# Hybrid attention and gated mixing block with squared-ReLU feed-forward layer

A Trainium2 kernel in raw Bass, and a series of changes to it. Each change is traced through the code, then its result is given.

Each engine runs its own instruction stream inside one `nc.Block()`, and semaphores are the only thing that orders the streams. Weights arrive by DMA in `w_raw` and `down_raw`. The scalar engine rounds each unit into `w_hi`, the vector engine writes the remainder into `w_lo`, and the tensor engine forms a `product` from three matmuls on those parts, with four ring slots guarded by `hi_made`, `lo_made` and `pe_done`. The feed-forward part runs four chunks of 22 items: eight up-projection units whose rectified and squared tiles go through `ff_act`, `s_raw`, `op_hi` and `op_lo`, then seven block products of two halves each. PSUM banks of the rotating products are copied into or combined with `sum1`, `sum2`, `sum4` and `sum6`, and `taken` tells the tensor engine when a bank can be written again.

## The inputs

The reference program's inputs, by name, type and shape:

~~~text
x: float32 [1, 512, 1024]
positions: int32 [1, 512]
w_in: float32 [1, 1024, 5632]
ln_v_gain: float32 [1, 1024]
ln_v_bias: float32 [1, 1024]
w_spatial: float32 [1, 8, 128, 128]
b_spatial: float32 [1, 8, 128]
sinks: float32 [1, 16]
w_a: float32 [1, 1024, 1024]
w_b: float32 [1, 1024, 1024]
w_o: float32 [1, 1024, 1024]
norm_mix_pre: float32 [1, 1024]
norm_mix_post: float32 [1, 1024]
w_ff_in: float32 [1, 1024, 4096]
w_ff_out: float32 [1, 4096, 1024]
norm_ff_pre: float32 [1, 1024]
norm_ff_post: float32 [1, 1024]
~~~

## The kernel

This version passes the check below. Parts that the changes do not touch are left out, as marked.

~~~python
from contextlib import ExitStack
import numpy as np
import concourse.bass as bass
from concourse import mybir
F32 = mybir.dt.float32
F32R = mybir.dt.float32r
I32 = mybir.dt.int32
ACT = mybir.ActivationFunctionType
ALU = mybir.AluOpType
P = 128
D = 1024
S = 512
TT = S // P
KT = D // P
HD = 64
NQ = D // HD
NKV = NQ // 4
QPK = NQ // NKV
NH = NQ + 2 * NKV
ROT = HD // 4 // 2
GROUPS = 8
FF = 4 * D
IN_W = 3 * D + 2 * NKV * HD + 2 * D
EPS = 1e-6
SCRATCH = 1024
ROOT_MEAN = D ** -0.5
NEG = -1e30
WARM_UP = 40
SLOTS = 4
UNIT = KT * P
COL = 512
C_U, C_V, C_Q = 0, D, 2 * D
C_KV = C_Q + D
C_GATES = C_KV + 2 * NKV * HD
U_QKV = 0
U_SIDE = U_QKV + 12
SIDE = 3 * KT
U_VSGU = U_SIDE + SIDE
U_WB = U_VSGU + 8
U_WA = U_WB + 8
U_WO = U_WA + 8
U_FF = U_WO + 8
CHUNKS = 4
FF_UNITS = FF // P // CHUNKS
PAIRS = FF_UNITS // 2
PRODUCTS = ["P1", "P5", "P6", "P7", "P4", "P3", "P2"]
ITEMS = FF_UNITS + 2 * len(PRODUCTS)
UNITS = U_FF + CHUNKS * ITEMS
LEFT = {"P1": 0, "P2": 1, "P4": 2, "P5": 3, "P6": 4, "P7": 5, "P3": 6}
ROTATING = ["P1", "P6", "P4", "P2"]
SUMS = ["T1a", "T1b", "T3a", "T2a", "T2b", "T3b", "T4a", "T4b"]
def item(c, n):
    return c * ITEMS + n
def product_item(c, name, h):
    return item(c, FF_UNITS + 2 * PRODUCTS.index(name) + h)
def up_slot(m):
    n = m % FF_UNITS
    return n if n < SLOTS else n % 2
def up_loads(m):
    return U_FF // SLOTS + sum(up_slot(x) == up_slot(m) for x in range(m + 1))
def ff_unit(m):
    return item(m // FF_UNITS, m % FF_UNITS)
def _pe_counts():
    unit_done, bank_done, n = {}, {}, 0
    def columns(first, units):
        nonlocal n
        for u in range(first, first + units):
            n += 1
            unit_done[u] = bank_done[u, 0] = n
# ... lines 70 to 109 left out
UNIT_DONE, BANK_DONE = _pe_counts()
BLOCK_COUNTS = SLOTS - 1 + TT
A_SIDE = 2 * TT
A_VSGU = A_SIDE + SIDE
A_WO = A_VSGU + 2 * TT
A_FF = A_WO + TT
V_KV = 0
V_WB = V_KV + TT
V_WA = V_WB + KT
V_WO = V_WA + KT
V_FF = V_WO + TT
Q_MIX = TT - 1
T_QK = TT
T_FF = T_QK + KT + NKV
SIDE_AHEAD = 4
STEPS = TT * NKV
SLOT_COUNT = STEPS + 2
SIDE_K_STEPS = (SIDE - SIDE_AHEAD) * KT
WO_ORDER = {
# ... lines 129 to 135 left out
def _before(kind, other):
    order = WO_ORDER["act"]
    return [sum(k == other for k, _ in order[:order.index((kind, t))]) for t in range(TT)]
SQX_BEFORE, SQ_BEFORE = _before("sq", "sqx"), _before("sqx", "sq")
def k_steps_until(slot):
    light, heavy, drain = 7, 10, 6
    if slot >= STEPS:
        return SIDE_K_STEPS - (SLOT_COUNT - 1 - slot) * drain
    return light * min(slot + 1, NKV) + heavy * max(slot + 1 - NKV, 0)
def side_finished(slot):
    before = k_steps_until(slot - 1) // KT if slot else 0
    return range(SIDE_AHEAD + before, SIDE_AHEAD + k_steps_until(slot) // KT)
def mix_groups_after(unit):
    return {3: [0, 1], 4: [2, 3], 5: [4, 5], 6: [6, 7]}.get(unit, [])
def _two_pi_parts():
    rest, parts = 2 * np.pi, []
    for low in (-9, -21, -33):
        part = np.floor(rest * 2.0 ** -low) * 2.0 ** low
        parts.append(float(part))
        rest -= part
    return parts + [float(np.float32(rest))]
TWO_PI = _two_pi_parts()
ROUND = 1.5 * 2.0 ** 23
PI32 = 3.1415925
INV_FREQ = [float(np.float32(500000.0 ** (-2 * i / (2 * ROT)))) for i in range(ROT)]
def hybrid_block(nc, x, positions, w_in, ln_v_gain, ln_v_bias, w_spatial, b_spatial, sinks, w_a, w_b,
# ... lines 162 to 165 left out
    def rows(w):
        return w[0].rearrange("(k p) n -> p k n", p=P)
    w_in_v, w_a_v, w_b_v, w_o_v = rows(w_in), rows(w_a), rows(w_b), rows(w_o)
    w_ff_in_v, w_ff_out_v = rows(w_ff_in), rows(w_ff_out)
    with ExitStack() as ctx:
        def sem(name):
            return ctx.enter_context(nc.semaphore(name))
        def keep(name, shape, dt=F32):
            return ctx.enter_context(nc.sbuf_tensor(name, shape, dt))
# ... lines 175 to 178 left out
        def group(stack, spec):
            return [stack.enter_context(nc.sbuf_tensor(n, s, d)) for n, s, d in spec]
# ... lines 181 to 184 left out
        ctx.enter_context(nc.sbuf_tensor("region_a", [P, 2 * KT * S], F32))
# ... lines 186 to 244 left out
        ctx.enter_context(nc.sbuf_tensor("region_b", [P, 26624], F32))
        acc = ctx.enter_context(nc.psum_tensor("acc", [P, 4, COL], F32))
        aux = ctx.enter_context(nc.psum_tensor("aux", [P, 4, COL], F32))
# ... lines 248 to 290 left out
        def right_raw(name, h):
            pairs = slice(2 * h, 2 * h + 2)
            if name in ("P5", "P6", "P4"):
                return t_raw[:, pairs]
            row, col = {"P1": (0, 0), "P7": (0, 1), "P2": (1, 0), "P3": (1, 1)}[name]
            return down_raw[:, pairs, row, col * COL:(col + 1) * COL]
        block = ctx.enter_context(nc.Block())
        def stationary(ring, j):
            return ring[:, j].rearrange("p (k n) -> p k n", k=KT)
        def moving(ring, j):
            return ring[:, j].rearrange("p (k n) -> p k n", n=COL)
        @block.sync
        def _(sp):
            def slot_free(u):
                sp.wait_ge(lo_made, u - SLOTS + 1)
            def load_columns(j, w, col):
                sp.dma_start(stationary(w_raw, j), w[:, 0:KT, col]).then_inc(w_loaded[j], 16)
            def load_rows(j, w, k, col):
                sp.dma_start(moving(w_raw, j), w[:, k:k + 2, col]).then_inc(w_loaded[j], 16)
            def load_x(t):
                sp.dma_start(x0[:, t], x_v[:, t]).then_inc(x_in[t], 16)
# ... lines 312 to 357 left out
            def load_up(m):
                c, n = divmod(m, FF_UNITS)
                if n >= SLOTS:
                    sp.wait_ge(lo_made, U_FF + ff_unit(m - 4 if n < 6 else m - 2) + 1)
                elif c == 0:
                    slot_free(U_FF + m)
                elif n < 2:
                    sp.wait_ge(lo_made, U_FF + ff_unit(c * FF_UNITS - 2 + n) + 1)
                else:
                    sp.wait_ge(lo_made, U_FF + product_item(c - 1, "P4", n - 2) + 1)
                load_columns(up_slot(m), w_ff_in_v, slice(m * P, (m + 1) * P))
            def load_down(c, j):
                if c:
                    sp.wait_ge(lo_made, U_FF + item(c, 0))
                elif j >= 2:
                    sp.wait_ge(turned, T_FF + TT)
                k = c * FF_UNITS + 2 * j
                sp.dma_start(down_raw[:, j], w_ff_out_v[:, k:k + 2, :]).then_inc(down_loaded[j], 16)
            for c in range(CHUNKS):
# ... lines 377 to 386 left out
                if c == 0:
                    sp.wait_ge(pe_done, UNIT_DONE[U_FF - 1])
                    sp.dma_start(g_ff_post[:], norm_ff_post[0:1, :].to_broadcast([P, D])).then_inc(g_ff_in, 16)
            for n, t in enumerate((2, 3)):
# ... lines 391 to 400 left out
            def after(ins):
                steps[0] += 1
                ins.then_inc(pool_step, 1)
                pool.wait_ge(pool_step, steps[0])
# ... lines 405 to 408 left out
            def power(norm, t, signal):
                nc.gpsimd.tensor_tensor(rstd[:, norm, t:t + 1], var_eps[:, norm, t:t + 1], neg_half[:],
                                        ALU.pow).then_inc(signal, 1)
            def inv_sqrt(mean, norm, t, signal):
                after(nc.gpsimd.tensor_scalar(var_eps[:, norm, t:t + 1], mean, EPS, None, ALU.add))
                power(norm, t, signal)
# ... lines 415 to 425 left out
            def part(pT, block):
                pattern, sign, op = ([[0, QPK], [-1, P]], 1, ALU.is_gt) if block == 0 else (
                    [[0, QPK], [1, P]], -1, ALU.is_ge)
                return nc.gpsimd.affine_select(out=pT[:, block].rearrange("p (h q) -> p h q", q=P),
                                               in_=pT[:, 1].rearrange("p (h q) -> p h q", q=P), compare_op=op,
                                               fill=0.0, base=0, pattern=pattern, channel_multiplier=sign)
# ... lines 432 to 445 left out
            def halves(part, norm, t, signal):
                after(nc.gpsimd.tensor_tensor(var_eps[:, norm, t:t + 1], ssq_eps[:, part // 4, t:t + 1],
                                              ssq[:, part + 1, t:t + 1], ALU.add))
                power(norm, t, signal)
            def first_half(part, counted):
                pool.wait_ge(ssq_act, counted)
                after(nc.gpsimd.tensor_scalar(ssq_eps[:, part // 4], ssq[:, part], EPS, None, ALU.add))
# ... lines 453 to 471 left out
        def _(act):
            def round_unit(j, loads, used):
                act.wait_ge(w_loaded[j], loads)
                if used is not None:
                    act.wait_ge(pe_done, used)
                nc.scalar.activation(w_hi[:, j], w_raw[:, j], ACT.Copy).then_inc(hi_made, 1)
            def hi_of(u):
                round_unit(u % SLOTS, 16 * (u // SLOTS + 1), UNIT_DONE[u - SLOTS] if u >= SLOTS else None)
            def hi_after(i, u, per=SLOTS):
                counts = UNIT_DONE[u + per] - UNIT_DONE[u]
                round_unit(u % SLOTS, i * (16 * per // SLOTS) + 16 * (u // SLOTS + 2), i * counts + UNIT_DONE[u])
            act.dma_start(pos_i[:], pos_v, allow_slow_non_contiguous=True).then_inc(consts_in, 16)
            act.dma_start(sink_b[:], sinks[0:1, :].to_broadcast([P, NQ])).then_inc(consts_in, 16)
            def turned_tile(t):
                p = 2 * (t % 2)
                return aux[:, p:p + 2].rearrange("p a (k s) -> p (a k) s", s=P)
            def turn_hi(base, t, hi):
                act.wait_ge(turned, base + t + 1)
                nc.scalar.activation(hi[:, :, t * P:(t + 1) * P], turned_tile(t), ACT.Copy).then_inc(turned_hi, 1)
            def square(t):
                act.wait_ge(x_in[t], 16)
                if t > 1:
                    act.wait_ge(ssq_act, t - 1)
                nc.scalar.activation(probs[:].rearrange("p h k -> p (h k)"), x0[:, t], ACT.Square, scale=ROOT_MEAN,
                                     accum_out=ssq[:, 0, t:t + 1]).then_inc(ssq_act, 1)
# ... lines 497 to 510 left out
            def q_out(b, t):
                act.wait_ge(pe_done, BANK_DONE[(b + 1) * SLOTS - 1, t])
                nc.scalar.activation(qk[:, t, b * 8:(b + 1) * 8, :], acc[:, t].rearrange("p (h d) -> p h d", d=HD),
                                     ACT.Copy, scale=HD ** -0.5).then_inc(acc_to_act, 1)
# ... lines 515 to 529 left out
            def side_out(n):
                act.wait_ge(pe_done, UNIT_DONE[U_SIDE + n])
                dst = gates[:, n] if n < 2 * KT else u_sb[:, n - 2 * KT]
                nc.scalar.activation(dst, acc[:, n % 2], ACT.Copy).then_inc(acc_to_act, 1)
                hi_of(U_SIDE + n + SLOTS)
            for n in range(SIDE_AHEAD):
# ... lines 536 to 576 left out
            for b in range(2):
# ... lines 578 to 594 left out
                for t in range(TT):
                    act.wait_ge(pe_done, BANK_DONE[U_VSGU + (b + 1) * SLOTS - 1, t])
                    nc.scalar.activation(v_sgu[:, t, b * COL:(b + 1) * COL], acc[:, t],
                                         ACT.Gelu_apprx_tanh).then_inc(acc_to_act, 1)
                hi_of(U_VSGU + (b + 2) * SLOTS - 1)
# ... lines 600 to 611 left out
            for j in range(SLOTS):
                if j == SLOTS - 1:
                    for t in range(TT):
                        act.wait_ge(pe_done, BANK_DONE[U_WO + SLOTS - 1, t])
                        nc.scalar.activation(mix[:, t, 0:COL], acc[:, t], ACT.Copy).then_inc(acc_to_act, 1)
                hi_of(U_WO + SLOTS + j)
            def mix_square(part, t, src, signal):
                if part:
                    act.wait_ge(*part)
                nc.scalar.activation(junk_wo[:, 0:src.shape[1]], src, ACT.Square, scale=ROOT_MEAN,
                                     accum_out=ssq[:, t[0], t[1]:t[1] + 1]).then_inc(signal, 1)
            act.wait_ge(wo_in, 32)
            for t in range(TT):
                act.wait_ge(acc_to_act, A_WO + t + 1)
                mix_square((ssq_act, Q_MIX + t), (1, t), mix[:, t, 0:COL], ssq_act)
            for kind, t in WO_ORDER["act"]:
                if kind == "sq":
                    act.wait_ge(pe_done, BANK_DONE[U_FF - 1, t])
                    if t:
                        act.wait_ge(ssq_x1, min(t, SQX_BEFORE[t]))
                    mix_square((ssq_act, Q_MIX + TT + t), (2, t), acc[:, t], ssq_act)
                elif kind == "sqx":
                    act.wait_ge(x1_made, t + 1)
                    act.wait_ge(ssq_act, Q_MIX + TT + SQ_BEFORE[t])
                    mix_square((ssq_x1, t) if t else None, (3, t), x1[:, t], ssq_x1)
                elif kind == "turn":
                    turn_hi(T_FF, t, actB_hi)
                else:
                    hi_of(U_FF + t)
            def hi_up(m):
                j = up_slot(m)
                act.wait_ge(w_loaded[j], 16 * up_loads(m))
                r = ff_unit(m)
                act.wait_ge(pe_done, UNIT_DONE[U_FF + r - SLOTS])
                nc.scalar.activation(w_hi[:, r % SLOTS], w_raw[:, j], ACT.Copy).then_inc(hi_made, 1)
            def hi_down(c, name, h):
                if name == "P1":
                    act.wait_ge(down_loaded[2 * h], 16 * (c + 1))
                    act.wait_ge(down_loaded[2 * h + 1], 16 * (c + 1))
                elif name in ("P5", "P6", "P7", "P4"):
                    made = {"P5": "T1", "P6": "T2", "P7": "T3", "P4": "T4"}[name] + "ab"[h]
                    act.wait_ge(t_made, c * len(SUMS) + SUMS.index(made) + 1)
                r = product_item(c, name, h)
                act.wait_ge(pe_done, UNIT_DONE[U_FF + r - SLOTS])
                nc.scalar.activation(moving(w_hi, r % SLOTS), right_raw(name, h), ACT.Copy).then_inc(hi_made, 1)
            def hi_ahead(r):
                c, n = divmod(r + SLOTS, ITEMS)
                if c == CHUNKS:
                    return
                if n < FF_UNITS:
                    hi_up(c * FF_UNITS + n)
                else:
                    k, h = divmod(n - FF_UNITS, 2)
                    hi_down(c, PRODUCTS[k], h)
            def ff_square(n, src, half, t):
                act.wait_ge(ff_ready, n + 1)
                if n:
                    act.wait_ge(ff_squared, n)
                nc.scalar.activation(ff_act[:, 0], src, ACT.Square, scale=ROOT_MEAN,
                                     accum_out=ssq[:, 4 + half, t:t + 1]).then_inc(ff_squared, 1)
            for c in range(CHUNKS):
                for n in range(FF_UNITS):
                    m, j = c * FF_UNITS + n, n // 2
                    act.wait_ge(pe_done, UNIT_DONE[U_FF + item(c, n)])
                    if m >= 4:
                        act.wait_ge(op_lo_made, 3 * ((m - 4) // 2 + 1))
                    bank = n % (4 if c == 0 else 2)
                    nc.scalar.activation(ff_act[:, m % 4], acc[:, bank], ACT.Relu).then_inc(relu_made, 1)
                    hi_ahead(item(c, n))
                    act.wait_ge(sq_made, m + 1)
                    if n % 2 == 0:
                        nc.scalar.activation(op_hi[:, j, 0], ff_act[:, m % 4, 0:2 * P],
                                             ACT.Copy).then_inc(op_hi_made, 1)
                    else:
                        nc.scalar.activation(op_hi[:, j, 1:3].rearrange("p a s -> p (a s)"), ff_act[:, m % 4],
                                             ACT.Copy).then_inc(op_hi_made, 1)
                        act.wait_ge(s_made, 4 * (c * PAIRS + j + 1))
                        nc.scalar.activation(op_hi[:, j, 3:7].rearrange("p a s -> p (a s)"),
                                             s_raw[:].rearrange("p a s -> p (a s)"),
                                             ACT.Copy).then_inc(op_hi_made, 1)
                for name in PRODUCTS:
                    hi_ahead(product_item(c, name, 0))
                    if c == 0 and name in ROTATING:
                        dst = {"P1": sum1, "P6": sum6, "P4": sum4, "P2": sum2}[name]
                        for p in range(2):
                            act.wait_ge(pe_done, BANK_DONE[U_FF + product_item(c, name, 1), p])
                            nc.scalar.activation(dst[:, p], acc[:, p], ACT.Copy).then_inc(taken, 1)
                    hi_ahead(product_item(c, name, 1))
                    if c == CHUNKS - 1 and name == "P3":
                        for p in range(2):
                            ff_square(p, sum6[:, p], 1, 2 + p)
                        for p in range(2):
                            ff_square(2 + p, sum4[:, p], 0, 2 + p)
            for p in range(2):
                ff_square(4 + p, sum1[:, p], 1, p)
            for p in range(2):
                ff_square(6 + p, sum2[:, p], 0, p)
        @block.vector
        def _(dve):
            steps = [0]
            def after(ins):
                steps[0] += 1
                ins.then_inc(dve_step, 1)
                dve.wait_ge(dve_step, steps[0])
            def lo_of(u, j):
                dve.wait_ge(hi_made, u + 1)
                nc.vector.tensor_tensor(w_lo[:, j], w_raw[:, j], w_hi[:, j].bitcast(F32),
                                        ALU.subtract).then_inc(lo_made, 1)
            def turned_tile(t):
                p = 2 * (t % 2)
                return aux[:, p:p + 2].rearrange("p a (k s) -> p (a k) s", s=P)
            def turn_lo(base, t, hi, lo):
                dve.wait_ge(turned_hi, base + t + 1)
                at = (slice(None), slice(None), slice(t * P, (t + 1) * P))
                nc.vector.tensor_tensor(lo[at], turned_tile(t), hi[at].bitcast(F32), ALU.subtract).then_inc(turned_lo, 1)
            dve.wait_ge(x_in[0], 16)
            nc.vector.tensor_tensor_reduce(scores_sb[:].rearrange("p h k -> p (h k)"), x0[:, 0], x0[:, 0],
                                           1.0 / D, 0.0, ALU.mult, ALU.add, ssq[:, 0, 0:1]).then_inc(ssq_dve, 1)
            def norm(t):
                dve.wait_ge(rstd_made, t + 1)
                nc.vector.scalar_tensor_tensor(x0[:, t], x0[:, t], rstd[:, 0, t:t + 1], g_pre[:], ALU.mult,
                                               ALU.mult).then_inc(normed, 1)
            dve.wait_ge(g_pre_in, 16)
            norm(0)
# ... lines 736 to 745 left out
            lo_of(3, 3)
            def stt(o, a, s, b, op0=ALU.mult, op1=ALU.add):
                after(nc.vector.scalar_tensor_tensor(o, a, s, b, op0, op1))
            def ts(o, a, s1, s2, op0, op1=ALU.bypass):
                if s2 is None:
                    after(nc.vector.tensor_scalar(o, a, s1, None, op0))
                else:
                    after(nc.vector.tensor_scalar(o, a, s1, s2, op0, op1))
# ... lines 754 to 884 left out
            def layer_norm(t):
                dve.wait_ge(ln_var, t + 1)
                after(nc.vector.scalar_tensor_tensor(v_sgu[:, t], v_sgu[:, t], ln_mv[:, t, 0:1], ln_g[:],
                                                     ALU.subtract, ALU.mult))
                dve.wait_ge(rstd_made, TT + t + 1)
                nc.vector.scalar_tensor_tensor(v_sgu[:, t], v_sgu[:, t], rstd[:, 1, t:t + 1], ln_b[:],
                                               ALU.mult, ALU.add).then_inc(v_normed, 1)
            for n in range(KT):
                if n < 2:
# ... lines 894 to 897 left out
                dve.wait_ge(pe_done, UNIT_DONE[U_WB + n])
                nc.vector.tensor_tensor(own, acc[:, n % 4], own, ALU.mult).then_inc(acc_to_dve, 1)
                lo_of(U_WB + n + SLOTS, n % SLOTS)
                for g in mix_groups_after(n):
# ... lines 902 to 907 left out
                    u_g = u_sb[:, g].rearrange("p (c t) -> p c t", t=P)
                    nc.vector.tensor_tensor(u_g, u_g, tmp, ALU.mult).then_inc(a_made, 1)
                    dve.wait_ge(a_hi, g + 1)
                    nc.vector.tensor_tensor(actB_lo[:, g], u_sb[:, g], actB_hi[:, g].bitcast(F32),
                                            ALU.subtract).then_inc(a_lo, 1)
            dve.wait_ge(sig_made, 4)
            with dve.Fori(0, 2) as i:
                for j in range(SLOTS):
                    at = lambda k0: gates[:, bass.ds(i * SLOTS + (k0 + j), 1)].rearrange("p k s -> p (k s)")
                    dve.wait_ge(pe_done, i * SLOTS + UNIT_DONE[U_WA + j])
                    nc.vector.tensor_tensor(at(0), acc[:, j], at(0), ALU.mult).then_inc(acc_to_dve, 1)
                    dve.wait_ge(acc_to_dve, i * SLOTS + (V_WA + j + 1))
                    nc.vector.tensor_tensor(at(0), at(0), at(KT), ALU.add).then_inc(merged, 1)
                    dve.wait_ge(merged_hi, i * SLOTS + (j + 1))
                    dst = bass.ds(i * SLOTS + j, 1)
                    nc.vector.tensor_tensor(actA_lo[:, dst].rearrange("p k s -> p (k s)"), at(0),
                                            actA_hi[:, dst].rearrange("p k s -> p (k s)").bitcast(F32),
                                            ALU.subtract).then_inc(merged_lo, 1)
# ... lines 926 to 930 left out
            for t in range(TT):
                dve.wait_ge(ssq_act, Q_MIX + t + 1)
                last = nc.vector.tensor_tensor(mix[:, t, 0:COL], mix[:, t, 0:COL], g_mix_post[:, 0:COL], ALU.mult)
            last.then_inc(half_scaled, 1)
            for kind, t in WO_ORDER["dve"]:
                if kind == "mix":
                    dve.wait_ge(ssq_act, Q_MIX + TT + t + 1)
                    nc.vector.tensor_tensor(mix[:, t, COL:D], acc[:, t], g_mix_post[:, COL:D],
                                            ALU.mult).then_inc(acc_to_dve, 1)
                elif kind == "x1":
                    dve.wait_ge(rstd_mix, t + 1)
                    dve.wait_ge(acc_to_dve, V_WO + t + 1)
                    if t == 0:
                        dve.wait_ge(half_scaled, 1)
                    nc.vector.scalar_tensor_tensor(x1[:, t], mix[:, t], rstd[:, 2, t:t + 1], x1[:, t], ALU.mult,
                                                   ALU.add).then_inc(x1_made, 1)
                elif kind == "norm":
                    dve.wait_ge(rstd_x1, t + 1)
                    dve.wait_ge(x1_made, t + 1)
                    nc.vector.scalar_tensor_tensor(mix[:, t], x1[:, t], rstd[:, 3, t:t + 1], g_ff_pre[:], ALU.mult,
                                                   ALU.mult).then_inc(normed, 1)
                elif kind == "turn":
                    turn_lo(T_FF, t, actB_hi, actB_lo)
                else:
                    lo_of(U_FF + t, t)
            def lo_ahead(r):
                r += SLOTS
                c, n = divmod(r, ITEMS)
                if c == CHUNKS:
                    return
                dve.wait_ge(hi_made, U_FF + r + 1)
                if n < FF_UNITS:
                    m = c * FF_UNITS + n
                    nc.vector.tensor_tensor(w_lo[:, r % SLOTS], w_raw[:, up_slot(m)],
                                            w_hi[:, r % SLOTS].bitcast(F32), ALU.subtract).then_inc(lo_made, 1)
                else:
                    k, h = divmod(n - FF_UNITS, 2)
                    nc.vector.tensor_tensor(moving(w_lo, r % SLOTS), right_raw(PRODUCTS[k], h),
                                            moving(w_hi, r % SLOTS).bitcast(F32), ALU.subtract).then_inc(lo_made, 1)
            def weight_sum(c, name):
                h = "ab".index(name[2])
                pairs = slice(2 * h, 2 * h + 2)
                t = t_raw[:, pairs]
                b11, b12 = down_raw[:, pairs, 0, 0:COL], down_raw[:, pairs, 0, COL:D]
                b21, b22 = down_raw[:, pairs, 1, 0:COL], down_raw[:, pairs, 1, COL:D]
                o, x, y = {"T1": (t, b12, b11), "T3": (b12, b22, b12), "T2": (t, b22, t), "T4": (t, t, b21)}[name[:2]]
                if name[:2] == "T1":
                    dve.wait_ge(down_loaded[2 * h], 16 * (c + 1))
                    dve.wait_ge(down_loaded[2 * h + 1], 16 * (c + 1))
                if name[:2] in ("T2", "T4"):
                    made = {"T2": "T1", "T4": "T2"}[name[:2]] + name[2]
                    dve.wait_ge(t_made, c * len(SUMS) + SUMS.index(made) + 1)
                nc.vector.tensor_tensor(o, x, y, ALU.subtract).then_inc(t_made, 1)
            merges = [0]
            def merge(o, a, b, op=ALU.add, signal=None):
                ins = nc.vector.tensor_tensor(o, a, b, op)
                if signal is not None:
                    ins.then_inc(signal, 1)
                else:
                    merges[0] += 1
                    ins.then_inc(merge_step, 1)
            def merged_so_far():
                dve.wait_ge(merge_step, merges[0])
            for c in range(CHUNKS):
                last = c == CHUNKS - 1
                for n in range(FF_UNITS):
                    m, j = c * FF_UNITS + n, n // 2
                    f = ff_act[:, m % 4]
                    dve.wait_ge(relu_made, m + 1)
                    nc.vector.tensor_tensor(f, f, f, ALU.mult).then_inc(sq_made, 1)
                    lo_ahead(item(c, n))
                    dve.wait_ge(sq_made, m + 1)
                    if n % 2 == 0:
                        if m >= 2:
                            dve.wait_ge(op_hi_made, 3 * (c * PAIRS + j))
                        nc.vector.tensor_tensor(s_raw[:, 2], f[:, 0:2 * P], f[:, 2 * P:S],
                                                ALU.subtract).then_inc(s_made, 1)
                        if n == 2:
                            weight_sum(c, "T1a")
                        if n == 4:
                            weight_sum(c, "T1b")
                        if n == 6:
                            weight_sum(c, "T3a")
                        if n == 0 and last:
                            dve.wait_ge(taken, 8 * c)
                            merge(sum2[:], sum2[:], sum1[:])
                            merge(sum6[:], sum6[:], sum1[:])
                        dve.wait_ge(op_hi_made, 3 * (c * PAIRS + j) + 1)
                        nc.vector.tensor_tensor(op_lo[:, j, 0], f[:, 0:2 * P], op_hi[:, j, 0].bitcast(F32),
                                                ALU.subtract).then_inc(op_lo_made, 1)
                        if n == 6:
                            weight_sum(c, "T2a")
                    else:
                        e = ff_act[:, (m - 1) % 4]
                        count = 4 * (c * PAIRS + j)
                        nc.vector.tensor_tensor(s_raw[:, 0], e[:, 2 * P:S], f[:, 2 * P:S],
                                                ALU.add).then_inc(s_made, 1)
# ... lines 1028 to 1031 left out
                        nc.vector.tensor_tensor(s_raw[:, 3], f[:, 0:2 * P], s_raw[:, 1],
                                                ALU.subtract).then_inc(s_made, 1)
                        dve.wait_ge(op_hi_made, 3 * (c * PAIRS + j) + 2)
                        nc.vector.tensor_tensor(op_lo[:, j, 1:3].rearrange("p a s -> p (a s)"), f,
                                                op_hi[:, j, 1:3].rearrange("p a s -> p (a s)").bitcast(F32),
                                                ALU.subtract).then_inc(op_lo_made, 1)
                        dve.wait_ge(op_hi_made, 3 * (c * PAIRS + j) + 3)
                        dve.wait_ge(s_made, count + 4)
                        nc.vector.tensor_tensor(op_lo[:, j, 3:7].rearrange("p a s -> p (a s)"),
                                                s_raw[:].rearrange("p a s -> p (a s)"),
                                                op_hi[:, j, 3:7].rearrange("p a s -> p (a s)").bitcast(F32),
                                                ALU.subtract).then_inc(op_lo_made, 1)
                def bank_done(name, p):
                    dve.wait_ge(pe_done, BANK_DONE[U_FF + product_item(c, name, 1), p])
                def gain(n, src, half, t):
                    cols = slice(half * COL, (half + 1) * COL)
                    dve.wait_ge(ff_ready, n + 1)
                    nc.vector.tensor_tensor(down_raw[:, t, 0, cols], src, g_ff_post[:, cols],
                                            ALU.mult).then_inc(gained, 1)
                for name in PRODUCTS:
                    at = FF_UNITS + 2 * PRODUCTS.index(name)
                    for made in {8: ["T2b"], 10: ["T4a"]}.get(at, []):
                        weight_sum(c, made)
                    lo_ahead(item(c, at))
                    for made in {8: ["T3b"], 10: ["T4b"]}.get(at, []):
                        weight_sum(c, made)
                    if 0 < c and not last and name in ROTATING:
                        dst = {"P1": sum1, "P6": sum6, "P4": sum4, "P2": sum2}[name]
                        for p in range(2):
                            bank_done(name, p)
                            nc.vector.tensor_tensor(dst[:, p], acc[:, p], dst[:, p], ALU.add).then_inc(taken, 1)
                    if last and name == "P1":
                        merged_so_far()
                        for p in range(2):
                            bank_done(name, p)
                            merge(sum2[:, p], acc[:, p], sum2[:, p])
                            merge(sum6[:, p], acc[:, p], sum6[:, p], signal=taken)
                    if last and name == "P6":
                        for p in range(2):
                            bank_done(name, p)
                            merge(sum6[:, p], acc[:, p], sum6[:, p], signal=taken)
                        dve.wait_ge(taken, 8 * c + 4)
                        merge(sum1[:], acc[:, 2:4], sum6[:])
                    if last and name == "P7":
                        bank_done(name, 1)
                        merge(sum6[:], aux[:, 0:2], sum6[:])
                        merged_so_far()
                        merge(sum4[:], sum6[:], sum4[:], ALU.subtract)
                        merged_so_far()
                        for p in range(2):
                            merge(sum6[:, p], acc[:, 2 + p], sum6[:, p], signal=ff_ready)
                    if last and name == "P4":
                        merged_so_far()
                        for p in range(2):
                            bank_done(name, p)
                            ins = nc.vector.tensor_tensor(sum4[:, p], sum4[:, p], acc[:, p], ALU.subtract)
                            ins.then_inc(ff_ready, 1)
                    if last and name == "P3":
                        for p in range(2):
                            bank_done(name, p)
                            merge(sum1[:, p], aux[:, 2 + p], sum1[:, p], signal=ff_ready)
                    lo_ahead(item(c, at + 1))
                    if last and name == "P4":
                        dve.wait_ge(ff_ready, 4)
                        dve.wait_ge(g_ff_in, 16)
                        for p in range(2):
                            gain(p, sum6[:, p], 1, 2 + p)
                        for p in range(2):
                            gain(2 + p, sum4[:, p], 0, 2 + p)
                    if last and name == "P3":
                        for p in range(2):
                            gain(4 + p, sum1[:, p], 1, p)
                        for t in (2, 3):
                            dve.wait_ge(rstd_ff, t - 1)
                            dve.wait_ge(gained, 4)
                            nc.vector.scalar_tensor_tensor(x1[:, t], down_raw[:, t, 0], rstd[:, 4, t:t + 1], x1[:, t],
                                                           ALU.mult, ALU.add).then_inc(y_made, 1)
            for p in range(2):
                dve.wait_ge(pe_done, BANK_DONE[UNITS - 1, p])
                nc.vector.tensor_tensor(sum2[:, p], acc[:, p], sum2[:, p], ALU.add).then_inc(ff_ready, 1)
                gain(6 + p, sum2[:, p], 0, p)
                dve.wait_ge(rstd_ff, 3 + p)
                for h in (1, 0):
                    cols = slice(h * COL, (h + 1) * COL)
                    dve.wait_ge(gained, 5 + p if h else 7 + p)
                    nc.vector.scalar_tensor_tensor(x1[:, p, cols], down_raw[:, p, 0, cols], rstd[:, 4, p:p + 1],
                                                   x1[:, p, cols], ALU.mult, ALU.add).then_inc(y_made, 1)
        @block.tensor
        def _(pe):
            def product(o, a, b, first, last):
                (a_hi, a_lo), (b_hi, b_lo) = a, b
                nc.tensor.matmul(o, a_hi, b_hi, start=first, stop=False)
                nc.tensor.matmul(o, a_hi, b_lo, start=False, stop=False)
                return nc.tensor.matmul(o, a_lo, b_hi, start=False, stop=last)
            def columns_unit(j, acts, bank, ks=range(KT)):
                hi, lo = stationary(w_hi, j), stationary(w_lo, j)
                for k in ks:
                    m = product(acc[:, bank], (hi[:, k], lo[:, k]), (acts[0][:, k], acts[1][:, k]),
                                k == 0, k == KT - 1)
                return m
            def rows_step(j, acts, k0, t, first, last):
                hi, lo = moving(w_hi, j), moving(w_lo, j)
                for q in range(2):
                    at = (slice(None), k0 + q, slice(t * P, (t + 1) * P))
                    m = product(acc[:, t], (acts[0][at], acts[1][at]), (hi[:, q], lo[:, q]),
                                first and q == 0, last and q == 1)
                return m
            def rows_block(acts, first_unit, units=SLOTS, bank_free=None, acts_ready=None):
                for n in range(units):
                    pe.wait_ge(lo_made, first_unit + (n + 1))
                    if acts_ready:
                        acts_ready(n)
                    for t in range(TT):
                        if n == 0 and bank_free:
                            bank_free(t)
                        m = rows_step(n % SLOTS, acts, 2 * n, t, n == 0, n == units - 1)
                        if n == units - 1 or t == TT - 1:
                            m.then_inc(pe_done, 1)
            actA, actB = (actA_hi, actA_lo), (actB_hi, actB_lo)
            def turn_tile(base, tile, t):
                pe.wait_ge(normed, (TT if base else 0) + t + 1)
                if t >= 2:
                    pe.wait_ge(turned_lo, base + t - 1)
                for k in range(KT):
                    m = nc.tensor.transpose(aux[:, 2 * (t % 2) + k // 4, (k % 4) * P:(k % 4 + 1) * P],
                                            tile[:, t, k * P:(k + 1) * P], ident[:])
                m.then_inc(turned, 1)
# ... lines 1159 to 1179 left out
            def side_k(n, k):
                if k == 0:
                    pe.wait_ge(lo_made, U_SIDE + n + 1)
                    if n < 2:
                        pe.wait_ge(acc_to_dve, V_KV + n + 1)
                    else:
                        pe.wait_ge(acc_to_act, A_SIDE + n - 1)
                m = columns_unit(n % SLOTS, actB, n % 2, [k])
                if k == KT - 1:
                    m.then_inc(pe_done, 1)
# ... lines 1190 to 1218 left out
            def turn_probs(s):
                pe.wait_ge(p_normed, s + 1)
                if s >= 2:
                    pe.wait_ge(pT_lo_made, s - 1)
                for h in range(QPK):
                    m = nc.tensor.transpose(aux[:, 2 + s % 2, P * h:P * h + P], probs[:, h, P:2 * P], ident[:])
                m.then_inc(pT_done, 1)
# ... lines 1226 to 1253 left out
            def vsgu_banks(t):
                if t < 2:
                    pe.wait_ge(acc_to_act, A_VSGU - 1 + t)
                else:
                    pe.wait_ge(o_sum_made, STEPS - 3 + t)
# ... lines 1259 to 1294 left out
            def half_unit(j, tokens):
                for k in range(KT):
                    hi, lo = stationary(w_hi, j)[:, k], stationary(w_lo, j)[:, k]
                    m = product(acc[:, j, tokens], (hi, lo), (actB_hi[:, k, tokens], actB_lo[:, k, tokens]),
                                k == 0, k == KT - 1)
                return m
# ... lines 1301 to 1310 left out
            for j in range(SLOTS):
                pe.wait_ge(lo_made, U_FF + j + 1)
                pe.wait_ge(acc_to_dve, V_WO + j + 1)
                pe.wait_ge(turned_lo, T_FF + 2)
# ... lines 1315 to 1320 left out
            BANKS = {"P1": acc[:, 0:2], "P6": acc[:, 0:2], "P4": acc[:, 0:2], "P2": acc[:, 0:2],
                     "P5": acc[:, 2:4], "P7": aux[:, 0:2], "P3": aux[:, 2:4]}
            def bank_free(c, name, p):
                if name in ROTATING:
                    n = 2 * ROTATING.index(name) + p
                    if n < 2:
                        pe.wait_ge(relu_made, (c + 1) * FF_UNITS - 1 + p)
                    elif name == "P2" and c == CHUNKS - 1:
                        pe.wait_ge(ff_ready, 3 + p)
                    else:
                        pe.wait_ge(taken, 8 * c + n - 1)
                elif c == 0 and name == "P5":
                    pe.wait_ge(relu_made, FF_UNITS - 1 + p)
            def item_product(c, name, h, p):
                r = product_item(c, name, h)
# ... lines 1336 to 1344 left out
            def operands(c, name, h):
                pe.wait_ge(lo_made, U_FF + product_item(c, name, h) + 1)
                pe.wait_ge(op_lo_made, 3 * (c * PAIRS + 2 * h + 1) + {"P1": 1, "P4": 2, "P2": 2}.get(name, 3))
            for c in range(CHUNKS):
                for n in range(FF_UNITS if c else FF_UNITS - SLOTS):
                    if c == 0:
                        n += SLOTS
                    pe.wait_ge(lo_made, U_FF + item(c, n) + 1)
                    if c == 0:
                        pe.wait_ge(relu_made, n - 3)
                    elif n < 2:
                        pe.wait_ge(taken, 8 * c - 1 + n)
                    else:
                        pe.wait_ge(relu_made, c * FF_UNITS + n - 1)
                    m = columns_unit(item(c, n) % SLOTS, actB, n % (4 if c == 0 else 2))
                    m.then_inc(pe_done, 1)
# ... lines 1361 to 1378 left out
INPUTS = ["x", "positions", "w_in", "ln_v_gain", "ln_v_bias", "w_spatial", "b_spatial", "sinks", "w_a", "w_b",
          "w_o", "norm_mix_pre", "norm_mix_post", "w_ff_in", "w_ff_out", "norm_ff_pre", "norm_ff_post"]
def kernel(**inputs):
# ... lines 1382 to 1385 left out
    for name in INPUTS:
        a = np.ascontiguousarray(inputs[name])
        arrays[f"in_{name}"] = a
        args.append(nc.dram_tensor(f"in_{name}", a.shape, mybir.dt.from_np(a.dtype), kind="ExternalInput").ap())
    result = nc.dram_tensor("out", (1, S, D), F32, kind="ExternalOutput").ap()
# ... lines 1391 to 1394 left out
~~~

## The check

Each version is built for the chip and then run in the instruction-level simulator with its race detector on. The run must end, and the outputs must be finite and agree with the reference within bounds. A version can fail by a data race (a PSUM bank conflict among them), a semaphore race, a deadlock, NaN or inf, wrong values, a read of memory that it has not written, or a refusal by the build. The simulator fills memory that was never written with NaN and refuses most reads of bytes that still belong to an earlier tile.

## Change 1, to the kernel above

~~~diff
--- before.py
+++ after.py
@@ -676,7 +676,10 @@
                     if m >= 4:
                         act.wait_ge(op_lo_made, 3 * ((m - 4) // 2 + 1))
                     bank = n % (4 if c == 0 else 2)
-                    nc.scalar.activation(ff_act[:, m % 4], acc[:, bank], ACT.Relu).then_inc(relu_made, 1)
+                    f = ff_act[:, m % 4]
+                    nc.scalar.activation(f, acc[:, bank], ACT.Relu).then_inc(relu_made, 1)
+                    act.wait_ge(relu_made, m + 1)
+                    nc.scalar.activation(f, f, ACT.Square).then_inc(sq_made, 1)
                     hi_ahead(item(c, n))
                     act.wait_ge(sq_made, m + 1)
                     if n % 2 == 0:
@@ -996,13 +999,11 @@
                 for n in range(FF_UNITS):
                     m, j = c * FF_UNITS + n, n // 2
                     f = ff_act[:, m % 4]
-                    dve.wait_ge(relu_made, m + 1)
-                    nc.vector.tensor_tensor(f, f, f, ALU.mult).then_inc(sq_made, 1)
                     lo_ahead(item(c, n))
                     dve.wait_ge(sq_made, m + 1)
                     if n % 2 == 0:
                         if m >= 2:
-                            dve.wait_ge(op_hi_made, 3 * (c * PAIRS + j))
+                            dve.wait_ge(op_lo_made, 3 * (c * PAIRS + j))
                         nc.vector.tensor_tensor(s_raw[:, 2], f[:, 0:2 * P], f[:, 2 * P:S],
                                                 ALU.subtract).then_inc(s_made, 1)
                         if n == 2:
~~~

The squaring of each rectified `ff_act` tile moves from the vector engine to the scalar engine, and the wait before `s_raw[:, 2]` is written changes from `op_hi_made` to `op_lo_made`. Two things are to be checked: whether `s_raw[:, 2]` is overwritten only after every read of the previous pair's `s_raw`, and whether `ff_act[:, m % 4]` is rewritten only after all its readers finish.

The previous pair's `s_raw` has two whole-buffer readers: the scalar copy into `op_hi[:, j, 3:7]`, that pair's third `op_hi_made`, and the vector subtraction into `op_lo[:, j, 3:7]`, its third `op_lo_made`. With g = `c * PAIRS + j`, the new wait asks for 3g, three increments from each of the g earlier pairs. The last of those subtractions itself stood behind `op_hi_made` at 3g. One wait therefore covers both readers. `sq_made` now comes from the scalar engine and does not show that the previous pair's last vector subtraction is complete, so this wait is what supplies that order. All 3g increments lie earlier in the vector stream.

Tile m replaces tile m - 4. Its Relu follows `act.wait_ge(op_lo_made, 3 * ((m - 4) // 2 + 1))`, which is 3 at m = 4 and 6 at m = 6. The third subtraction of that pair had waited for its three `op_hi_made` and for `s_made` at `count + 4`, so all copies and sums that read the tile are finished. The in-place Square waits for `relu_made` at m + 1, readers wait for `sq_made` at m + 1, and each tile still gives one increment.

Verdict: it passes the check.

Result: the version passed the check.

## Change 2, on top of change 1

~~~diff
--- before.py
+++ after.py
@@ -1003,7 +1003,7 @@
                     dve.wait_ge(sq_made, m + 1)
                     if n % 2 == 0:
                         if m >= 2:
-                            dve.wait_ge(op_lo_made, 3 * (c * PAIRS + j))
+                            dve.wait_ge(op_hi_made, 3 * (c * PAIRS + j))
                         nc.vector.tensor_tensor(s_raw[:, 2], f[:, 0:2 * P], f[:, 2 * P:S],
                                                 ALU.subtract).then_inc(s_made, 1)
                         if n == 2:
~~~

The vector engine's wait before it writes `s_raw[:, 2]` goes from `op_lo_made` to `op_hi_made`, with the same count. Two things are to be checked: whether the vector engine's own subtraction from `s_raw` into `op_lo[:, j, 3:7]` for the previous pair is known complete before that write, and whether the `op_hi_made` count covers the scalar engine's last copy out of `s_raw`.

In pair 0 the vector engine writes `s_raw[:, 3]`, the last of four `s_made`, then subtracts into `op_lo[:, j, 1:3]`, then reads all of `s_raw` for `op_lo[:, j, 3:7]`. At m = 2 it passes three waits before writing `s_raw[:, 2]`. `hi_made` in `lo_ahead` follows `hi_up(6)`, which waits on `w_loaded` and `pe_done`. `sq_made` at 3 follows the scalar Square of tile 2, whose Relu has no `op_lo_made` wait because m < 4. `op_hi_made` at 3 follows a scalar copy that waited for `s_made` at 4. None of them depends on the subtraction into `op_lo[:, j, 3:7]`.

The `op_hi_made` count itself is right: three increments per pair, the third from the copy out of `s_raw`. It orders the scalar reader and, through `s_made`, the vector instructions up to the write of `s_raw[:, 3]`, and it stops there.

So the write of `s_raw[:, 2]` is not ordered after the vector engine's own read of the same columns. Queue position is no substitute: the Trainium skill, page "VectorE: DVE Perf Modes", says that the drain between instructions is not a data-visibility fence.

Verdict: it fails with a data race.

Result: the version failed with a data race.

~~~text
RaceCondition: Single-core race (core 0)
WRITE(s_raw) without proper synchronization with prior op READ(s_raw) which is DVE instruction #583, but this WRITE is only synchronized with DVE instructions through #581.
Prior Instruction I-3008 : DVE TensorTensor wait:S[s_made]>=4 out=[dt.float32r@op_lo_set+768:[[7168, 128], [1, 1024]]] in=[dt.float32@s_raw_set:[[1024, 128], [1, 1024]], dt.float32@op_hi_set+768:[[7168, 128], [1, 1024]]] op=AluOpType.subtract  update:S[op_lo_made]++1
Current Instruction I-3013 : DVE TensorTensor wait:S[op_hi_made]>=3 out=[dt.float32@s_raw_set+512:[[1024, 128], [1, 256]]] in=[dt.float32@ff_act_set+1024:[[2048, 128], [1, 256]], dt.float32@ff_act_set+1280:[[2048, 128], [1, 256]]] op=AluOpType.subtract  update:S[s_made]++1
~~~

## Change 3, to the kernel above

~~~diff
--- before.py
+++ after.py
@@ -1066,7 +1066,7 @@
                             bank_done(name, p)
                             merge(sum2[:, p], acc[:, p], sum2[:, p])
                             merge(sum6[:, p], acc[:, p], sum6[:, p], signal=taken)
-                    if last and name == "P6":
+                    if name == "P6":
                         for p in range(2):
                             bank_done(name, p)
                             merge(sum6[:, p], acc[:, p], sum6[:, p], signal=taken)
~~~

The vector engine's merge block for `P6`, which adds into `sum6`, increments `taken` and writes `sum1`, now runs in every chunk instead of only the last. Two things are to be checked: whether `sum6` and `sum1` receive each chunk's contributions exactly once, and whether `taken` still advances by eight per chunk, as the waits in `bank_free` assume.

In chunk 0 the scalar engine's loop already handles `P6`: since `P6` is in `ROTATING`, it waits for `pe_done` at `BANK_DONE` of the second half and copies `acc[:, p]` into `sum6[:, p]`. The vector block, now reached with c = 0, calls `bank_done(name, p)`, a wait for the same count, and reads the same `acc[:, p]` and `sum6[:, p]`. Its preceding `lo_ahead` waits for the `hi_made` of `hi_ahead(product_item(c, name, 0))`, which the scalar engine issues before its copies, so it orders none of them.

Both engines are thus released together onto the PSUM bank of `acc[:, 0]` at p = 0. The Trainium skill, page "PSUM — Partial Sum Buffer", counts two engines' reads of one bank and quadrant as a collision. `sum6` also has two unordered writers. Chunks 1 and 2 would add `P6` twice and overwrite `sum1`, which holds `P1`; chunk 0 comes first.

In chunks 0 to 2 `taken` gets eight per chunk from four rotating products of two banks. The block adds two, making ten, so thresholds such as `8 * c + n - 1` are met early. That fault too follows the first `P6` read.

Verdict: it fails with a data race.

Result: the version failed with a data race.

~~~text
PsumBankConflict: PSUM bank conflict (core 0): DVE READ(acc) and the earlier Activation READ(acc) both use PSUM bank 0, partitions 0-31, and nothing orders them: the earlier instruction is Activation instruction #375 and engine DVE is only synchronized with Activation instructions through #374. Two engines may not access one 2048-byte PSUM bank within the same 32-partition quadrant at the same time, reads included and whether or not their bytes overlap (here partitions 0-127 on Activation and 0-127 on DVE): the bank is one single-ported RAM per partition and the hardware does not arbitrate. On trn2 the NEFF runs to completion and NRT reports TRAINIUM_NC_ERROR_TYPE_PSUM_COLLISION (NRT_EXEC_COMPLETED_WITH_ERR, code 1004), a colliding read can return corrupted data and a colliding Activation or DVE write is mostly dropped; measured for every pairing of a PE write, an Activation read or write and a DVE read or write in one block, clean across quadrants and across banks. Order the two with a semaphore wait, or put them on different banks. (neuron-cc's scheduler fences such pairs, in a pass concourse does not run; Tile serializes the accesses to each PSUM bank.)
[cut]
~~~

## Change 4, to the kernel above

~~~diff
--- before.py
+++ after.py
@@ -1002,7 +1002,7 @@
                     dve.wait_ge(sq_made, m + 1)
                     if n % 2 == 0:
                         if m >= 2:
-                            dve.wait_ge(op_hi_made, 3 * (c * PAIRS + j))
+                            dve.wait_ge(op_lo_made, 3 * (c * PAIRS + j))
                         nc.vector.tensor_tensor(s_raw[:, 2], f[:, 0:2 * P], f[:, 2 * P:S],
                                                 ALU.subtract).then_inc(s_made, 1)
                         if n == 2:
~~~

Before writing `s_raw[:, 2]`, the vector engine waits on `op_lo_made` instead of `op_hi_made`, at the same count. Two things are to be checked: whether that `op_lo_made` count implies that the scalar engine has finished copying the previous pair's `s_raw` into `op_hi`, and whether all of those increments come from instructions earlier in the vector engine's own stream.

Let g = `c * PAIRS + j`. The wait is now for `op_lo_made` at 3g. Each pair gives three such increments: for `op_lo[:, j, 0]`, `op_lo[:, j, 1:3]` and `op_lo[:, j, 3:7]`. Before the third, the vector engine runs `dve.wait_ge(op_hi_made, 3 * (c * PAIRS + j) + 3)` with its own pair's index, which for pair g - 1 is 3g. The scalar engine's third `op_hi_made` of a pair is the copy out of `s_raw`. Reaching 3g on `op_lo_made` therefore implies that this copy is finished, and also that the vector engine's own subtraction from `s_raw` is.

All `op_lo_made` increments are attached to vector instructions. At tile m = 2g the three of every pair from 0 to g - 1 stand earlier in that same stream, and they have passed their own waits. At m = 2 the threshold is 3, and at the start of chunk 1 it is 12, exactly four pairs of three. At m = 0 the guard `m >= 2` skips the wait. The wait needs only completion of instructions already issued, so no circle can form, and `s_raw[:, 2]` is written after every reader.

Verdict: it passes the check.

Result: the version passed the check.

## Change 5, to the kernel above

~~~diff
--- before.py
+++ after.py
@@ -1049,18 +1049,19 @@
                     nc.vector.tensor_tensor(down_raw[:, t, 0, cols], src, g_ff_post[:, cols],
                                             ALU.mult).then_inc(gained, 1)
                 for name in PRODUCTS:
-                    at = FF_UNITS + 2 * PRODUCTS.index(name)
-                    for made in {8: ["T2b"], 10: ["T4a"]}.get(at, []):
-                        weight_sum(c, made)
-                    lo_ahead(item(c, at))
-                    for made in {8: ["T3b"], 10: ["T4b"]}.get(at, []):
-                        weight_sum(c, made)
+                    for h in range(2):
+                        at = FF_UNITS + 2 * PRODUCTS.index(name) + h
+                        for made in {8: ["T2b"], 9: ["T3b"], 10: ["T4a"], 11: ["T4b"]}.get(at, []):
+                            weight_sum(c, made)
+                        lo_ahead(item(c, at))
                     if 0 < c and not last and name in ROTATING:
                         dst = {"P1": sum1, "P6": sum6, "P4": sum4, "P2": sum2}[name]
                         for p in range(2):
                             bank_done(name, p)
                             nc.vector.tensor_tensor(dst[:, p], acc[:, p], dst[:, p], ALU.add).then_inc(taken, 1)
-                    if last and name == "P1":
+                    if not last:
+                        continue
+                    if name == "P1":
                         merged_so_far()
                         for p in range(2):
                             bank_done(name, p)
~~~

The vector engine's product loop now runs the weight sums and `lo_ahead` for both halves before the accumulations, and skips the remaining body in all chunks but the last. Two things are to be checked: whether every item in every chunk gets exactly one `lo_ahead` and one `lo_made` increment, and whether the second half's `hi_made` wait can be met before the accumulations that now follow it.

The inner loop calls `lo_ahead(item(c, at))` for both halves, and `lo_ahead(item(c, at + 1))` still stands near the end of the body. Chunks 0 to 2 `continue` before it, so they stay at one call per item. Chunk 3 reaches it with `at` left at the second half's value. After `P1`, `at` is 9, and the trailing call is `lo_ahead(item(3, 10))`: r = 80, slot 80 % 4 = 0 of `w_lo`. The next iteration, `P5` with h = 0, has `at` = 10 and makes the same call. Between the two writes stand `weight_sum(3, "T4a")`, which waits for `t_made` at 28 from the earlier T2a, and `hi_made` at 149, already passed. Neither shows that the first write of slot 0 is complete, so the second is an unordered write over it.

The second half's `hi_made` wait can be met: it needs the tensor engine to finish that half, whose `bank_free` asks for `relu_made`, or for `taken` or `ff_ready` increments that belong to earlier products.

A further fault is the surplus `lo_made`, which releases `operands` an item early. It arises from the repeated write itself, so the race is met first.

Verdict: it fails with a data race.

Result: the version failed with a data race.

~~~text
RaceCondition: Single-core race (core 0)
WRITE(w_lo) without proper synchronization with prior op WRITE(w_lo) which is DVE instruction #847, but this WRITE is only synchronized with DVE instructions through #839.
Prior Instruction I-3500 : DVE TensorTensor wait:S[hi_made]>=149 out=[dt.float32r@w_lo_set:[[4096, 128], [1, 1024]]] in=[dt.float32@down_raw_set+512:[[8192, 128], [2048, 2], [1, 512]], dt.float32@w_hi_set:[[4096, 128], [1, 1024]]] op=AluOpType.subtract  update:S[lo_made]++1
Current Instruction I-3504 : DVE TensorTensor wait:S[hi_made]>=149 out=[dt.float32r@w_lo_set:[[4096, 128], [1, 1024]]] in=[dt.float32@down_raw_set+512:[[8192, 128], [2048, 2], [1, 512]], dt.float32@w_hi_set:[[4096, 128], [1, 1024]]] op=AluOpType.subtract  update:S[lo_made]++1
~~~

## Change 6, to the kernel above

~~~diff
--- before.py
+++ after.py
@@ -639,8 +639,8 @@
                 else:
                     hi_of(U_FF + t)
             def hi_up(m):
-                j = up_slot(m)
-                act.wait_ge(w_loaded[j], 16 * up_loads(m))
+                j = m if m < SLOTS else m % 2
+                act.wait_ge(w_loaded[j], 16 * (U_FF // SLOTS + 1 + (0 if m < SLOTS else (m - SLOTS) // 2 + 1)))
                 r = ff_unit(m)
                 act.wait_ge(pe_done, UNIT_DONE[U_FF + r - SLOTS])
                 nc.scalar.activation(w_hi[:, r % SLOTS], w_raw[:, j], ACT.Copy).then_inc(hi_made, 1)
@@ -690,7 +690,8 @@
                                              s_raw[:].rearrange("p a s -> p (a s)"),
                                              ACT.Copy).then_inc(op_hi_made, 1)
                 for name in PRODUCTS:
-                    hi_ahead(product_item(c, name, 0))
+                    for h in range(2):
+                        hi_ahead(product_item(c, name, h))
                     if c == 0 and name in ROTATING:
                         dst = {"P1": sum1, "P6": sum6, "P4": sum4, "P2": sum2}[name]
                         for p in range(2):
~~~

`hi_up` takes its `w_raw` slot and `w_loaded` count from formulas in `m`, and the scalar engine's product loop calls `hi_ahead` for both halves before the chunk-0 copies. Two things are to be checked: whether `hi_up`'s slot and count match `load_up` for every `m`, and whether each item gets exactly one `hi_ahead` and one `hi_made` increment.

`load_up` fills slot `up_slot(m)`. For m = 0 to 9 the new formulas agree with it: slots 0 to 3, then m % 2, with counts 18, 19, 20 and 21 times 16. At m = 10, n is 2 and `up_slot` gives 2 with count 19, while the formula gives slot 0 and count 22. That unit would be rounded from the wrong slot. `hi_up(10)` is first called from `hi_ahead(product_item(0, "P2", 0))`, near the end of chunk 0's products.

The second place is met earlier. The new loop calls `hi_ahead` for both halves, and the old `hi_ahead(product_item(c, name, 1))` after the chunk-0 copies is still there. For `P1` in chunk 0 that is item 9 twice: r = 13, slot 13 % 4 = 1 of `w_hi`, source `right_raw("P6", 1)`. The second call repeats waits already passed, `t_made` at 5 and `pe_done` at `UNIT_DONE[U_FF + 9]`. The two copies between them wait for item 9's banks, and the tensor engine's work on item 9 says nothing about item 13. Nothing shows that the first write of slot 1 is complete, so the second races with it. `hi_made` also runs one ahead.

Verdict: it fails with a data race.

Result: the version failed with a data race.

~~~text
RaceCondition: Single-core race (core 0)
WRITE(w_hi) without proper synchronization with prior op WRITE(w_hi) which is Activation instruction #369, but this WRITE is only synchronized with Activation instructions through #367.
Prior Instruction I-1483 : ACT Activation wait:S[pe_done]>=100 out=[dt.float32r@w_hi_set+1024:[[4096, 128], [1, 1024]]] in=[dt.float32@w_raw_set+3072:[[4096, 128], [1, 1024]], 0, 1, 0] func=ActivationFunctionType.Copy  update:S[hi_made]++1
Current Instruction I-1490 : ACT Activation wait:S[pe_done]>=100 out=[dt.float32r@w_hi_set+1024:[[4096, 128], [1, 1024]]] in=[dt.float32@w_raw_set+3072:[[4096, 128], [1, 1024]], 0, 1, 0] func=ActivationFunctionType.Copy  update:S[hi_made]++1
~~~

## Change 7, to the kernel above

~~~diff
--- before.py
+++ after.py
@@ -690,13 +690,13 @@
                                              s_raw[:].rearrange("p a s -> p (a s)"),
                                              ACT.Copy).then_inc(op_hi_made, 1)
                 for name in PRODUCTS:
-                    hi_ahead(product_item(c, name, 0))
+                    for h in range(2):
+                        hi_ahead(product_item(c, name, h))
                     if c == 0 and name in ROTATING:
                         dst = {"P1": sum1, "P6": sum6, "P4": sum4, "P2": sum2}[name]
                         for p in range(2):
                             act.wait_ge(pe_done, BANK_DONE[U_FF + product_item(c, name, 1), p])
                             nc.scalar.activation(dst[:, p], acc[:, p], ACT.Copy).then_inc(taken, 1)
-                    hi_ahead(product_item(c, name, 1))
                     if c == CHUNKS - 1 and name == "P3":
                         for p in range(2):
                             ff_square(p, sum6[:, p], 1, 2 + p)
~~~

In the scalar engine's product loop, `hi_ahead` for the second half moves ahead of the chunk-0 copies from `acc` that increment `taken`. Two things are to be checked: whether the `pe_done`, `t_made` and load waits inside that earlier `hi_ahead` can be met without the `taken` increments that now follow it, and whether `hi_made` still counts each item once and in order.

The moved `hi_ahead` waits for `pe_done` at `UNIT_DONE[U_FF + product_item(c, name, 1)]`. In chunk 0, `bank_free` asks `P1` and `P5` for `relu_made`, `P6` for `taken` at 1 and 2, `P4` for 3 and 4, `P2` for 5 and 6. Those are the copies of the preceding rotating product, issued in an earlier iteration, never the product's own two. `taken` at 7 and 8 guards chunk 1's first units, which come after `P2` is done.

For `t_made`, the second halves of `P1`, `P5` and `P6` prepare `P6`, `P7` and `P4`, needing T2b, T3b and T4b. The vector engine makes these in its `P1` and `P5` iterations, where chunk 0 has no wait on `taken`. The loads that `hi_up(9)` and `hi_up(11)` need wait for `lo_made` of items 7 and 17, both prepared earlier. Every wait can be met.

The trailing call is removed, so each product has two calls and a chunk's product loop has fourteen. Their sequence is still half 0, half 1, next product; the only semaphore that the copies between increment is `taken`. `hi_made` counts each item once, in order, and each `w_hi` slot remains guarded by `UNIT_DONE[U_FF + r - SLOTS]`.

Verdict: it passes the check.

Result: the version passed the check.
